# A change to a kernel

A Trainium2 kernel in Tile. Each change is traced through the code before it is run; then its result is given, and at the end why.

## The inputs

From the reference program:

~~~python
D_MODEL = 2048
BATCH = 1
SEQ = 256
DEPTH = 1
MIX_WIDTH = D_MODEL
SSM_WIDTH = MIX_WIDTH // 2
SSM_GROUP = 16
SSM_GROUPS = SSM_WIDTH // SSM_GROUP
SSM_STATE = 64
DT_MIN = 1e-3
DT_MAX = 1e-1
QK_NOPE_DIM = 128
QK_ROPE_DIM = 64
V_HEAD_DIM = 128
MLA_WIDTH = MIX_WIDTH - SSM_WIDTH
MLA_HEADS = MLA_WIDTH // V_HEAD_DIM
Q_LORA_RANK = D_MODEL // 4
KV_LORA_RANK = D_MODEL // 8
ROPE_THETA = 10000.0
Q_BLOCK = 128
IN_WIDTH = SSM_WIDTH + Q_LORA_RANK + KV_LORA_RANK + QK_ROPE_DIM
D_FF = ((8 * D_MODEL // 3 + 255) // 256) * 256
CONV_WIDTH = 3
RMS_EPS = 1e-6
kernel_name = 'hybrid_s5_mla_convffn_layer'
_first_inputs = setup_inputs
_narrow_inputs = setup_inputs
~~~

The reference program's inputs, by name, type and shape:

~~~text
x: float32 [1, 256, 2048]
positions: int32 [1, 256]
attn_norm_w: float32 [1, 2048]
w_in: float32 [1, 2048, 1856]
ssm_lambda_re: float32 [1, 64, 64]
ssm_lambda_im: float32 [1, 64, 64]
ssm_log_dt: float32 [1, 64]
ssm_b_re: float32 [1, 64, 64, 16]
ssm_b_im: float32 [1, 64, 64, 16]
ssm_c_re: float32 [1, 64, 16, 64]
ssm_c_im: float32 [1, 64, 16, 64]
ssm_d: float32 [1, 1024]
ssm_w_glu: float32 [1, 1024, 1024]
ssm_b_glu: float32 [1, 1024]
mla_q_norm_w: float32 [1, 512]
mla_w_uq: float32 [1, 512, 1536]
mla_kv_norm_w: float32 [1, 256]
mla_w_ukv: float32 [1, 256, 2048]
ssm_out_norm_w: float32 [1, 1024]
mla_out_norm_w: float32 [1, 1024]
w_out: float32 [1, 2048, 2048]
ffn_norm_w: float32 [1, 2048]
ffn_w_up: float32 [1, 2048, 11264]
ffn_conv_w: float32 [1, 3, 11264]
ffn_conv_b: float32 [1, 11264]
ffn_w_down: float32 [1, 5632, 2048]
final_norm_w: float32 [2048]
~~~

## The kernel

This version passes the check below. Parts that the changes do not touch are left out, as marked.

~~~python
import math
from contextlib import ExitStack
import numpy as np
import concourse.bass as bass
import concourse.tile as tile
from concourse import mybir
from concourse._compat import with_exitstack
from concourse.masks import make_identity
F32 = mybir.dt.float32
F32R = mybir.dt.float32r
I32 = mybir.dt.int32
AF = mybir.ActivationFunctionType
ALU = mybir.AluOpType
AX = mybir.AxisListType
PSUM = bass.MemoryType.PSUM
P = 128
STEPS = "12131330233300" + "110101101011" + "0101101010" + "111" + "1101101101101100"
T = 256
D = 2048
NPAIR = 32
EPS = 1e-6
SCALE = 192.0 ** -0.5
MAGIC = 12582912.0
# ... lines 24 to 27 left out
PIC = 3.1415925
HALF = 0.4999999
BF16 = mybir.dt.bfloat16
NEG = -(2.0 ** 126)
_PACK = [
# ... lines 33 to 38 left out
OFF = {}
# ... lines 40 to 43 left out
NPACK = _o
@with_exitstack
def layer_kernel(ctx: ExitStack, tc: tile.TileContext, pack, pos, xt, bk, w_in, w_kpe, w_uqn,
                 w_uqp, w_kn, w_v, w_glu, w_out, w_up, w_down, final_w, out):
    nc = tc.nc
    V, A, G_, PE, SP = nc.vector, nc.scalar, nc.gpsimd, nc.tensor, nc.sync
    const = ctx.enter_context(tc.tile_pool(name="const", bufs=1))
    wp = ctx.enter_context(tc.tile_pool(name="wp", bufs=3))
    r0 = ctx.enter_context(tc.tile_pool(name="r0", bufs=1, side="right"))
    psm = ctx.enter_context(tc.tile_pool(name="psm", bufs=3, space=PSUM))
    psw = ctx.enter_context(tc.tile_pool(name="psw", bufs=5, space=PSUM))
    def mm_bank():
        return psm.tile([P, 512], F32, tag="mm", name="mm")
    def wk_bank():
        return psw.tile([P, 512], F32, tag="wk", name="wk")
    def up_order(i):
        return ((0, 0), (1, 0), (0, 1), (1, 1)) if i == 0 else ((0, 0), (0, 1), (1, 0), (1, 1))
    SH, ROOM = 16, 64
    def placed(pool, shape, dtype, tag, name, sh):
        n = math.prod(shape[1:])
        t = pool.tile([P, n + ROOM], dtype, tag=tag, name=name)[:, sh:sh + n]
        if len(shape) == 2:
            return t
        names = "abc"[:len(shape) - 1]
        return t.rearrange(f"p ({' '.join(names)}) -> p {' '.join(names)}",
                           **{c: m for c, m in zip(names, shape[1:])})
    chunks = []
    u_order = [(ct, hf) for hf in range(2) for ct in range(5)] + [(ct, hf) for ct in range(5, 8) for hf in range(2)]
    KPE_AT = 8
    for i, (ct, hf) in enumerate(u_order):
        chunks.append(w_in[ct, hf])
        if i == KPE_AT:
            chunks.append(w_kpe)
    for ct in range(8, 14):
        for hf in range(2):
            chunks.append(w_in[ct, hf])
    heads_w = {"k": w_kn, "v": w_v, "qn": w_uqn, "qp": w_uqp}
    head_order = (("qn", 0), ("qn", 1), ("qp", 0), ("k", 0), ("qn", 2), ("k", 1), ("qp", 1), ("v", 0), ("qn", 3),
                  ("v", 1))
    for n, i in head_order:
        chunks.append(heads_w[n][i])
    turned = set()
    def out_chunks(half):
        for g in range(4):
            for k in range(0, 8, 2):
                turned.add(len(chunks))
                chunks.append(w_out[4 * g:4 * g + 4, half, :, 128 * k:128 * k + 256].rearrange("c p n -> p c n"))
    out_chunks(1)
    for i in range(8):
        chunks.append(w_glu[i])
    out_chunks(0)
    first_up = len(chunks)
    for i in range(44):
        for gv, hf in up_order(i):
            chunks.append(w_up[i, gv, hf])
    last_down = len(chunks) + 66
    for g in range(4):
        for i in range(22):
            chunks.append(w_down[g, i])
    raws, splits = {}, {}
    state = {"dma": 0, "prep": 0, "use": 0}
    more, extra = [], []
    PREP_AHEAD = 2
    def w_dma_to(n):
        while state["dma"] < min(n, len(chunks)):
            i = state["dma"]
            src = chunks[i]
            pool = more[0] if more and i % 5 in (1, 3) else wp
            raw = pool.tile([P, 1024], F32, tag="raw", name="raw")
            dst = raw.rearrange("p (c n) -> p c n", c=4) if i in turned else raw
            state["last"] = SP.dma_start(dst, src).ins
            raws[i] = raw
            state["dma"] += 1
    def urgent():
        return tc.high_priority(offset=200)
    def load_after(dst, src):
        with tc.issue_after(state["last"]):
            SP.dma_start(dst, src)
    def w_prep_to(n):
        while state["prep"] < min(n, len(chunks)):
            i = state["prep"]
            w_dma_to(i + 1)
            raw = raws.pop(i)
            if i == KPE_AT + 1:
                wt = wp.tile([P, 1024], F32, tag="hi", name="wt")
                V.tensor_tensor(out=wt.rearrange("p (k n) -> p k n", n=64),
                                in0=raw.rearrange("p (k n) -> p k n", n=64),
                                in1=prm("attn_w").unsqueeze(2).to_broadcast([P, 16, 64]), op=ALU.mult)
                splits[i] = (wt, None)
            else:
                if i >= last_down and (i - last_down) % 6 >= 3:
                    hi, lo = extra[(i - last_down) % 6 - 3]
                else:
                    hi = wp.tile([P, 1024], F32R, tag="hi", name="hi")
                    lo = placed(wp, [P, 1024], F32R, "lo", "lo", SH if first_up <= i < last_down - 66 else 0)
                h_, l_, r_ = hi, lo, raw
                if i in turned:
                    h_, l_ = (t.rearrange("p (k c n) -> p c k n", k=2, c=4) for t in (hi, lo))
                    r_ = raw.rearrange("p (c k n) -> p c k n", k=2, c=4)
                A.copy(h_, r_)
                V.tensor_tensor(out=l_, in0=r_, in1=h_.bitcast(F32), op=ALU.subtract)
                splits[i] = (hi, lo)
            state["prep"] += 1
            w_dma_to(i + 1 + (5 if more else 3))
    def w_next():
        i = state["use"]
        w_prep_to(i + 1 + PREP_AHEAD)
        state["use"] += 1
        return splits.pop(i)
    def mm3(ps, wh, wl, xh, xl, nk, first, last):
        for k in range(nk):
            PE.matmul(ps, wh(k), xh(k), start=(first and k == 0), stop=False)
            PE.matmul(ps, wh(k), xl(k), start=False, stop=False)
        for k in range(nk):
            PE.matmul(ps, wl(k), xh(k), start=False, stop=(last and k == nk - 1))
    def mm_wide(ps, wh, wl, xp, nk, first, last):
        n = ps.shape[-1] // 2
        for k in range(nk):
            PE.matmul(ps, wh(k), xp(k), start=(first and k == 0), stop=False)
        for k in range(nk):
            PE.matmul(ps[:, n:], wl(k), xp(k)[:, 0], start=False, stop=(last and k == nk - 1))
    def col(t, k, n=128):
        return t[:, k * n:(k + 1) * n]
    pk = const.tile([P, NPACK], F32, name="pk")
    NA0, NA1 = OFF["attn_w"][1], OFF["q_norm"][0]
    def prm(name, a=0, n=None):
        o, c = OFF[name]
        return pk[:, o + a:o + (c if n is None else a + n)]
    def quads(dtype, name):
        ts = [placed(r0, [P, 4, T], dtype, f"xh{i}", f"{name}{i}", 0) for i in range(4)]
        return lambda k: ts[k // 4][:, k % 4, :]
    xh = quads(F32R, "xh")
    xl = placed(r0, [P, 16, T], F32R, "xl", "xl", 0)
    xr = placed(r0, [P, 16, T], F32, "rA", "xr", 0)
    left1 = ExitStack()
    mid = left1.enter_context(tc.tile_pool(name="mid", bufs=1))
    cpool = left1.enter_context(tc.tile_pool(name="cpool", bufs=1))
    ssm_stack = ExitStack()
    sp = ssm_stack.enter_context(tc.tile_pool(name="sp", bufs=1))
    cA = cpool.tile([P, 2048], F32, tag="cA", name="cA")
    A.dma_start(pk[:, 0:NA0], pack[:, 0:NA0])
    spare = mid.tile([P, 2, 1024], F32R, tag="mB", name="spare")
    lead = []
    for c in range(3):
        raw = cA[:, 1024 * c:1024 * c + 1024] if c < 2 else mid.tile([P, 1024], F32, tag="mC", name="raw2")
        hl = (spare[:, 0], spare[:, 1]) if c == 0 else (wp.tile([P, 1024], F32R, tag="hi", name="hi"),
                                                        placed(wp, [P, 1024], F32R, "lo", "lo", 0))
        lead.append((raw, *hl))
    for k in range(0, 8, 2):
        SP.dma_start(xr[:, k:k + 2], xt[:, k:k + 2, :])
# ... lines 194 to 201 left out
    posi = const.tile([P, T], I32, tag="row", bufs=2, name="posi")
    epad = sp.tile([P, 8, 2, 2, 2, 16], F32, name="epad")
    clps = [sp.tile([P, 2, 4, 4, 2, 16], F32, name=f"clp{i}") for i in range(3)]
    mt = [sp.tile([P, 4, 4, 32], F32, name=f"mt{i}") for i in range(2)]
    spv = [sp.tile([P, 2, 4, 64], F32, name=f"spv{i}") for i in range(2)]
    ones = const.tile([P, P], F32, name="ones")
    V.memset(ones, 1.0)
    warm = const.tile([P, 1], F32, name="warm")
    A.activation(warm, ones[:, 0:1], AF.Square)
    wps = wk_bank()
    for _ in range(10):
        PE.matmul(wps[:, 0:128], ones, ones, start=True, stop=True)
    ident = const.tile([P, P], F32, name="ident")
    make_identity(nc, ident)
    eps_t = const.tile([P, 1], F32, name="eps_t")
    G_.memset(eps_t, EPS)
    eps4_t = const.tile([P, 1], F32, name="eps4_t")
    G_.memset(eps4_t, 4.0 * EPS)
    hpi = const.tile([P, 1], F32, name="hpi")
    G_.memset(hpi, math.pi / 2.0)
    mask = const.tile([P, P], BF16, name="mask")
    G_.memset(mask, 0.0)
    G_.affine_select(out=mask, in_=mask, pattern=[[-1, P]], compare_op=ALU.is_ge, fill=NEG,
                     base=0, channel_multiplier=1)
    identb = const.tile([P, P], BF16, name="identb")
    G_.tensor_copy(identb, ident)
    for t in [epad] + clps + mt + spv:
        G_.memset(t, 0.0)
    def flip(dst, src):
        for d, s in zip(dst, src):
            PE.transpose(d, s, ident)
    def tok_sums(parts, ps=None):
        ps = wk_bank() if ps is None else ps
        for h in range(2):
            for i, a in enumerate(parts):
                PE.matmul(ps[:, h:h + 1], a[:, 128 * h:128 * h + 128], ones[:, 0:1], start=(i == 0),
                          stop=(i == len(parts) - 1))
        return ps[:, 0:2]
    def tok_rsqrt(ps, n, eps=None):
        r = const.tile([P, 2], F32, tag="rtok", bufs=6, name="rtok")
        A.activation(r, ps, AF.Sqrt, bias=eps_t if eps is None else eps, scale=1.0 / n)
        V.reciprocal(out=r, in_=r)
        return r
    def tok_rows(r):
        ps = wk_bank()
        for h in range(2):
            PE.matmul(ps[:, 128 * h:128 * h + 128], r[:, h:h + 1].to_broadcast([P, P]), ident,
                      start=True, stop=True)
        return ps[:, :T]
    def split_scaled(hi, lo, src, w):
        A.activation(hi, src, AF.Copy, scale=w)
        V.scalar_tensor_tensor(out=lo, in0=src, scalar=w, in1=hi.bitcast(F32), op0=ALU.mult, op1=ALU.subtract)
    def x_prep(k0, n):
        for k in range(k0, k0 + n):
            split_scaled(xh(k), xl[:, k, :], xr[:, k, :], prm("attn_w", k, 1))
    xss = const.tile([P, 2, 4], F32, name="xss")
    def x_squares(g):
        for h in range(2):
            ps = wk_bank()
            flip([ps[:, 128 * c:128 * c + 128] for c in range(4)],
                 [xr[:, 4 * g + c, 128 * h:128 * h + 128] for c in range(4)])
            sq = sp.tile([P, 512], F32, tag="tv", bufs=2, name="sq")
            A.activation(sq, ps, AF.Square, accum_out=xss[:, h, g:g + 1])
    rx = const.tile([P, T], F32, name="rx")
    def wrap(dst, src, k):
        V.tensor_scalar(out=k, in0=src, scalar1=INV2PI, scalar2=MAGIC, op0=ALU.mult, op1=ALU.add)
        V.tensor_scalar(out=k, in0=k, scalar1=-MAGIC, scalar2=None, op0=ALU.add)
        yield
        V.scalar_tensor_tensor(out=dst, in0=k, scalar=-C1, in1=src, op0=ALU.mult, op1=ALU.add)
        V.scalar_tensor_tensor(out=dst, in0=k, scalar=-C2, in1=dst, op0=ALU.mult, op1=ALU.add)
        yield
        V.scalar_tensor_tensor(out=dst, in0=k, scalar=-C3, in1=dst, op0=ALU.mult, op1=ALU.add)
        V.tensor_scalar(out=dst, in0=dst, scalar1=PIC, scalar2=-PIC, op0=ALU.min, op1=ALU.max)
        yield
    NA = 288
    NW = NA + T
    cosT = const.tile([P, T], F32, name="cosT")
    sinT = const.tile([P, T], F32, name="sinT")
    pp = sp.tile([P, 2, 2, 128], F32, name="pp")
    wkk = sp.tile([P, 2, 2, 128], F32, name="wkk")
    r4 = sp.tile([P, 32], F32, name="r4")
    trn, trh, trl = (sp.tile([P, 32], F32, name=n) for n in ("trn", "trh", "trl"))
    iof = sp.tile([P, 64], F32, name="iof")
    def ssm_setup():
        big1 = mid.tile([P, 2048], F32, tag="mC", name="big1")
        big2 = placed(cpool, [P, 3072], F32, "cx", "big2", 0)
        used = [0, 0]
        def small(n):
            i = 0 if n > 500 and used[0] + n <= 2048 else 1
            t = (big1, big2)[i][:, used[i]:used[i] + n]
            used[i] += n
            assert used[1] <= 3072
            return t
        ang, angr, sn, cn = (small(NW) for _ in range(4))
        dt, lrdt, th, thr = (small(160) for _ in range(4))
        mag = small(NA)
        A.activation(dt, prm("log_dt"), AF.Exp)
        V.tensor_copy(ang[:, NA:], posi)
        V.tensor_scalar(out=ang[:, NA:], in0=ang[:, NA:], scalar1=prm("invf"), scalar2=None, op0=ALU.mult)
        V.tensor_tensor(out=lrdt, in0=prm("lam_re"), in1=dt, op=ALU.mult)
        V.tensor_tensor(out=th, in0=prm("lam_im"), in1=dt, op=ALU.mult)
        yield
        yield from wrap(thr, th, small(160))
        V.tensor_tensor(out=ang[:, 0:160].rearrange("p (l q) -> p l q", l=5),
                        in0=thr[:, 0:32].unsqueeze(1).to_broadcast([P, 5, 32]),
                        in1=prm("lpow").unsqueeze(2).to_broadcast([P, 5, 32]), op=ALU.mult)
        V.tensor_scalar(out=ang[:, 160:288], in0=thr[:, 32:160], scalar1=prm("kpow"), scalar2=None, op0=ALU.mult)
        for l in range(5):
            A.activation(mag[:, 32 * l:32 * l + 32], lrdt[:, 0:32], AF.Exp, scale=float(l))
        A.activation(mag[:, 160:288], lrdt[:, 32:160], AF.Exp, scale=prm("kpow"))
        yield
        yield from wrap(angr, ang, small(NW))
        phi = angr[:, 128:160]
        V.tensor_scalar(out=trn, in0=phi, scalar1=INV2PI, scalar2=None, op0=ALU.mult)
# ... lines 316 to 331 left out
        yield
        kr, ki = ar[:, 160:288], ai[:, 160:288]
        A.copy(wkk[:, 0, 0], kr)
        A.copy(wkk[:, 0, 1], ki)
        A.activation(wkk[:, 1, 0], ki, AF.Copy, scale=-1.0)
        A.copy(wkk[:, 1, 1], kr)
        lr, li = prm("lam_re", 0, 32), prm("lam_im", 0, 32)
        nr, den, t1, zr, zi = (small(32) for _ in range(5))
        ni = ai[:, 32:64]
        V.tensor_scalar(out=nr, in0=ar[:, 32:64], scalar1=-1.0, scalar2=None, op0=ALU.add)
        V.tensor_tensor(out=den, in0=lr, in1=lr, op=ALU.mult)
        V.tensor_tensor(out=t1, in0=li, in1=li, op=ALU.mult)
        V.tensor_tensor(out=den, in0=den, in1=t1, op=ALU.add)
        V.reciprocal(out=den, in_=den)
        yield
        V.tensor_tensor(out=zr, in0=nr, in1=lr, op=ALU.mult)
        V.tensor_tensor(out=t1, in0=ni, in1=li, op=ALU.mult)
        V.tensor_tensor(out=zr, in0=zr, in1=t1, op=ALU.add)
        V.tensor_tensor(out=zr, in0=zr, in1=den, op=ALU.mult)
        V.tensor_tensor(out=zi, in0=ni, in1=lr, op=ALU.mult)
        V.tensor_tensor(out=t1, in0=nr, in1=li, op=ALU.mult)
        V.tensor_tensor(out=zi, in0=zi, in1=t1, op=ALU.subtract)
        V.tensor_tensor(out=zi, in0=zi, in1=den, op=ALU.mult)
        yield
        pt = small(128).rearrange("p (q l) -> p q l", l=4)
        arv = ar[:, 0:128].rearrange("p (l q) -> p q l", l=4)
        aiv = ai[:, 0:128].rearrange("p (l q) -> p q l", l=4)
        zrb = zr.unsqueeze(2).to_broadcast([P, 32, 4])
        zib = zi.unsqueeze(2).to_broadcast([P, 32, 4])
        def pv(s, c):
            return pp[:, s, c].rearrange("p (q l) -> p q l", l=4)
        V.tensor_tensor(out=pv(0, 0), in0=arv, in1=zrb, op=ALU.mult)
        V.tensor_tensor(out=pt, in0=aiv, in1=zib, op=ALU.mult)
        V.tensor_tensor(out=pv(0, 0), in0=pv(0, 0), in1=pt, op=ALU.subtract)
        V.tensor_tensor(out=pv(0, 1), in0=arv, in1=zib, op=ALU.mult)
        yield
        V.tensor_tensor(out=pt, in0=aiv, in1=zrb, op=ALU.mult)
        V.scalar_tensor_tensor(out=pv(0, 1), in0=pv(0, 1), scalar=-1.0, in1=pt, op0=ALU.mult, op1=ALU.subtract)
        A.copy(pp[:, 1, 0], pp[:, 0, 1])
        V.tensor_scalar(out=pp[:, 1, 1], in0=pp[:, 0, 0], scalar1=-1.0, scalar2=None, op0=ALU.mult)
        io = sp.tile([P, 64], I32, name="io")
        G_.iota(io, pattern=[[1, 64]], base=0, channel_multiplier=0)
        G_.tensor_copy(iof, io)
        yield
    tabs = {}
    def ssm_table(b):
        if b == 0:
            tabs["t"] = placed(r0, [P, 2, NPAIR, 64], F32, "rA", "tabc", 0)
        tcos, tsin = tabs["t"][:, 0], tabs["t"][:, 1]
        def tb(name):
            return sp.tile([P, 8, 64], F32, tag="tv" if b % 2 else "tp", bufs=2, name=name)
        bs_ = slice(8 * b, 8 * b + 8)
        iob = iof.unsqueeze(1).to_broadcast([P, 8, 64])
        f, g, kk = tsin[:, 8 * b:8 * b + 8, :], tcos[:, 8 * b:8 * b + 8, :], tb("kk")
        for dst, part in ((kk, trn), (f, trh), (g, trl)):
            G_.tensor_tensor(out=dst, in0=iob, in1=part[:, bs_].unsqueeze(2).to_broadcast([P, 8, 64]), op=ALU.mult)
        yield
        V.tensor_scalar(out=kk, in0=kk, scalar1=MAGIC, scalar2=None, op0=ALU.add)
        V.tensor_scalar(out=kk, in0=kk, scalar1=-MAGIC, scalar2=None, op0=ALU.add)
        V.tensor_tensor(out=f, in0=f, in1=kk, op=ALU.subtract)
        yield
        V.tensor_tensor(out=f, in0=f, in1=g, op=ALU.add)
        V.tensor_scalar(out=f, in0=f, scalar1=HALF, scalar2=-HALF, op0=ALU.min, op1=ALU.max)
        yield
        A.activation(g, f, AF.Abs)
        A.activation(f, f, AF.Sin, scale=2.0 * math.pi)
        A.activation(g, g, AF.Sin, bias=hpi, scale=-2.0 * math.pi)
        yield
    bks, gms = {}, {}
    def ssm_load(b):
        if b < 8:
            t = sp.tile([P, 1024], F32, tag="bkt", bufs=3, name="bkt")
            load_after(t, bk[b])
            bks[b] = t
    def ssm_in_products(b):
        bkt = bks[b][:, 0:512].rearrange("p (s n h) -> p s n h", s=2, h=16)
        e1 = sp.tile([P, 2, 16, 16], F32, tag="tv", bufs=2, name="e1")
        e2 = sp.tile([P, 2, 16, 16], F32, tag="tv", bufs=2, name="e2")
        for s, e in ((0, e1), (1, e2)):
            V.tensor_tensor(out=e, in0=bkt[:, s].unsqueeze(1).to_broadcast([P, 2, 16, 16]),
                            in1=wkk[:, s, :, 16 * b:16 * b + 16].unsqueeze(3).to_broadcast([P, 2, 16, 16]),
                            op=ALU.mult)
        ev1 = e1.rearrange("p c (q g f) h -> p (c q) g f h", q=4, g=2)
        ev2 = e2.rearrange("p c (q g f) h -> p (c q) g f h", q=4, g=2)
        for g in range(2):
            V.tensor_tensor(out=epad[:, :, g, :, g, :], in0=ev1[:, :, g], in1=ev2[:, :, g], op=ALU.add)
    def ssm_in_mats(b):
        gm = sp.tile([P, 2, 4, 128], F32, tag="gm", bufs=2, name="gm")
        V.transpose(out=gm.rearrange("p c q m -> p (c q m)"),
                    in_=epad.rearrange("p a g f e h -> p (a g f e h)"))
        gms[b] = gm
    def ssm_out_mats(b, c):
# ... lines 424 to 426 left out
        m1 = sp.tile([P, 4, 4, 16], F32, tag="tm", bufs=2, name="m1")
        m2 = sp.tile([P, 4, 4, 16], F32, tag="tm", bufs=2, name="m2")
        for s, m in ((0, m1), (1, m2)):
            G_.tensor_tensor(
                out=m, in0=ci[:, s].unsqueeze(2).to_broadcast([P, 4, 4, 16]),
                in1=pp[:, s, c].rearrange("p (q l) -> p q l", l=4)[:, cb, :].unsqueeze(3)
                .to_broadcast([P, 4, 4, 16]), op=ALU.mult)
        G_.tensor_tensor(out=m1, in0=m1, in1=m2, op=ALU.add)
        for g in range(2):
            hp = slice(64 * g, 64 * g + 64)
            A.copy(clp[hp, c, :, :, g, :], m1[hp])
    uT = mid.tile([P, 8, T], F32, tag="mB", name="uT")
    u4_ = [None]
    def ssm_spread(c0):
        if c0 == 0:
            u4_[0] = mid.tile([P, 8, 4, 64], F32, tag="mC", name="u4")
        cs_ = slice(c0, c0 + 4)
        for q in range(4):
            for j in range(4):
                A.copy(u4_[0][32 * j:32 * j + 32, cs_, q, :], uT[32 * q:32 * q + 32, cs_, 64 * j:64 * j + 64])
            yield
    psvs, psks, yT = {}, {}, [None]
    def ssm_v(b):
        gm = gms.pop(b)
        psv = wk_bank().rearrange("p (c q i) -> p c q i", c=2, q=4)
        for c in range(2):
            for q in range(4):
                for g in range(2):
                    hp = slice(64 * g, 64 * g + 64)
                    PE.matmul(psv[hp, c, q], gm[:, c, q, hp], u4_[0][:, b, q, :], start=True, stop=True)
        psvs[b] = psv
    def ssm_k(b):
        clp = clps[b % 3]
        bsp = bks[b][:, 512:768].rearrange("p (c q n) -> p c q n", c=2, q=4)
        pk4 = wk_bank().rearrange("p (q n) -> p q n", q=4)
        for q in range(0, 4, 2):
            for c in range(2):
                for o in range(2):
                    PE.matmul(pk4[32 * o:32 * o + 32, q, :], bsp[:, c, q + o],
                              clp[:, c, q + o].rearrange("p l g h -> p (l g h)"),
                              start=(c == 0), stop=(c == 1))
        psks[b] = pk4
    def ssm_m(b):
        pk4 = psks.pop(b)
        ddt = bks.pop(b)[:, 768:896].rearrange("p (q n) -> p q n", q=4)
        m = mt[b % 2]
        for o in range(2):
            op_ = slice(32 * o, 32 * o + 32)
            diag = pk4[op_, 0:4:2, 0:32]
            V.tensor_tensor(out=diag, in0=diag, in1=ddt[op_, o:4:2], op=ALU.add)
        for j in range(4):
            jp = slice(32 * j, 32 * j + 32)
            for o in range(2):
                A.copy(m[jp, o:4:2, j:4, :], pk4[32 * o:32 * o + 32, 0:4:2, 0:32 * (4 - j)])
    BC = [P, 2, 4, 64]
    shs = {}
    def ssm_rot(b):
# ... lines 484 to 486 left out
        d0 = sp.tile(BC, F32, tag="d0", name="d0")
        A.copy(d0, r4[:, qs].unsqueeze(1).unsqueeze(3).to_broadcast(BC))
        G_.memset(d0[:, :, :, 0:1], 0.0)
        cb = tcos[:, qs, :].unsqueeze(1).to_broadcast(BC)
        sb = tsin[:, qs, :].unsqueeze(1).to_broadcast(BC)
        ta = sp.tile(BC, F32, tag="tv", bufs=2, name="ta")
        tb = sp.tile(BC, F32, tag="tv", bufs=2, name="tb")
# ... lines 494 to 497 left out
        sh = sp.tile(BC, F32, tag="sh", name="sh")
        def fl(t):
            return t.rearrange("p c q i -> p (c q i)")
# ... lines 501 to 503 left out
    def ssm_back(b):
        sh, cb, sb = shs.pop(b)
        tc_ = sp.tile(BC, F32, tag="tp", bufs=2, name="tc_")
        td = sp.tile(BC, F32, tag="tp", bufs=2, name="td")
        G_.tensor_tensor(out=tc_, in0=sh, in1=cb, op=ALU.mult)
        G_.tensor_tensor(out=td, in0=sh, in1=sb, op=ALU.mult)
        s = spv[b % 2]
        G_.tensor_tensor(out=s[:, 0, :, 1:64], in0=tc_[:, 0, :, 0:63], in1=td[:, 1, :, 0:63], op=ALU.subtract)
        G_.tensor_tensor(out=s[:, 1, :, 1:64], in0=td[:, 0, :, 0:63], in1=tc_[:, 1, :, 0:63], op=ALU.add)
    def ssm_y(b):
        if b == 0:
            yT[0] = mid.tile([P, 8, T], F32, tag="mB", name="yT")
# ... lines 516 to 518 left out
        for j in range(4):
            for t in range(3):
                for q in range(4):
                    w = m[:, q, j] if t == 0 else clp[:, t - 1, q, j].rearrange("p g h -> p (g h)")
                    PE.matmul(psy[32 * q:32 * q + 32, j], w, u4_[0][:, b, q, :] if t == 0 else s[:, t - 1, q, :],
                              start=(t == 0), stop=(t == 2))
        A.activation(yT[0][:, b].rearrange("p (i j) -> p j i", j=4), psy, AF.Gelu_apprx_tanh)
# ... lines 526 to 548 left out
    slots = [int(c) for c in STEPS]
    def pace():
        bg_step(slots.pop(0))
    def bg_step(n=1):
        for _ in range(n):
            while bg:
                try:
                    next(bg[0])
                    break
                except StopIteration:
                    bg.pop(0)
    def bg_finish():
        while bg:
            bg_step()
    def lead_chunks():
        for k in range(0, 8, 2):
            x_prep(k, 2)
            w = slice(128 * k, 128 * k + 256)
            for raw, hi, lo in lead:
                A.copy(hi[:, w], raw[:, w])
                V.tensor_tensor(out=lo[:, w], in0=raw[:, w], in1=hi[:, w].bitcast(F32), op=ALU.subtract)
            for c, (raw, hi, lo) in enumerate(lead):
                mm3(ups[c], lambda q: col(hi, k + q), lambda q: col(lo, k + q), lambda q: xh(k + q),
                    lambda q: xl[:, k + q, :], 2, k == 0, False)
    def u_pre(i):
        if i == 3:
            load_after(pk[:, NA0:NA1], pack[:, NA0:NA1])
            load_after(posi, pos.partition_broadcast(P))
        elif i == 5:
            ssm_load(0)
            ssm_load(1)
        elif i == 8:
            load_after(pk[:, NA1:], pack[:, NA1:])
    def u_background():
        yield from ssm_setup()
        ssm_out_mats(0, 0)
        ssm_in_products(0)
        yield
        ssm_out_mats(0, 1)
        ssm_in_mats(0)
        set_up.append(True)
        yield
        gs = [ssm_table(b) for b in range(4)]
        for _ in range(4):
            for g in gs:
                next(g)
            yield
        while not u_done:
            yield
        for c in (0, 4):
            for _ in ssm_spread(c):
                pass
            yield
        yield from ssm_main()
    def in_chunk(ps, hf):
        wh, wl = w_next()
        mm3(ps, lambda k: col(wh, k), lambda k: col(wl, k),
            lambda k: xh(8 * hf + k), lambda k: xl[:, 8 * hf + k, :], 8, hf == 0, hf == 1)
    kpe = const.tile([P, T], F32, name="kpe")
    kp = cA[:, 0:T]
    kps = cA[:, T:2 * T]
    def kpe_chunk():
        w, _ = w_next()
        kb = [wk_bank()[64 * o:64 * o + 64, :T] for o in range(2)]
        for k in range(0, 16, 2):
            for o in range(2):
                PE.matmul(kb[o], col(w, k + o, 64), xr[:, k + o, :], start=(k == 0), stop=(k == 14))
        with urgent():
            for o in range(2):
# ... lines 618 to 623 left out
    def kpe_turn():
        G_.tensor_tensor(out=kp, in0=kp, in1=cosT, op=ALU.mult)
        G_.tensor_tensor(out=kps, in0=kps, in1=sinT, op=ALU.mult)
        G_.tensor_tensor(out=kpe, in0=kp, in1=kps, op=ALU.add)
    ups = {c: mm_bank()[:, :T] for c in range(3)}
    done = []
# ... lines 630 to 632 left out
    x_prep(8, 8)
    bg.append(u_background())
    for i, (ct, hf) in enumerate(u_order):
        if i < 3:
            continue
        u_pre(i)
        if ct not in ups:
            ups[ct] = (wk_bank if ct in (3, 4) else mm_bank)()[:, :T]
        in_chunk(ups[ct], hf)
        if hf == 1:
            done.append(ct)
        for g in {3: (0, 1), 4: (2,), 5: (3,)}.get(i, ()):
            x_squares(g)
        if i == 6:
            xs = const.tile([P, 2], F32, tag="rtok", bufs=6, name="xs")
# ... lines 648 to 663 left out
    kpe_turn()
    u_done.append(True)
    chl = placed(cpool, [P, 12, T], F32R, "cx", "chl", 3 * SH)
    ch, cl = chl[:, 0:6], chl[:, 6:12]
    qpt = cpool.tile([P, 4, T], F32, name="qpt")
    csq = cA[:, 2 * T:8 * T].rearrange("p (c t) -> p c t", t=T)
    def c_tile(i, ps, w):
        split_scaled(ch[:, i], cl[:, i], ps, w)
        A.activation(csq[:, i], ps, AF.Square)
    def c_norm():
# ... lines 674 to 680 left out
        V.tensor_tensor(out=rc.rearrange("p (a h) -> p a h", a=2), in0=rc.rearrange("p (a h) -> p a h", a=2),
                        in1=rx_tok.unsqueeze(1).to_broadcast([P, 2, 2]), op=ALU.mult)
        yield
        A.copy(rkb, tok_rows(rkv))
# ... lines 685 to 687 left out
    rkb = const.tile([P, T], F32, name="rkb")
    rx2, rc = (const.tile([P, 4], F32, name=n) for n in ("rx2", "rc"))
    rqs, rqn = (const.tile([P, 2], F32, name=n) for n in ("rqs", "rqn"))
# ... lines 691 to 695 left out
    def after_chunk():
        for g in gens:
            with urgent():
                next(g, None)
        pace()
    for ct in range(8, 14):
        ps = mm_bank()[:, :T]
        for hf in range(2):
            in_chunk(ps, hf)
            after_chunk()
        with urgent():
            if ct < 12:
                c_tile(ct - 8, ps, prm("q_norm", ct - 8, 1))
            else:
                c_tile(ct - 8, ps, prm("kv_norm", ct - 12, 1))
        if ct == 13:
            gens.append(c_norm())
    qk = [placed(r0, [P, 2, 2, T], F32, f"xh{i}", f"qk{i}", 0) for i in range(4)]
    qv = placed(r0, [P, 12, T], F32, "xl", "qv", 0)
    qpe = qv[:, 0:4]
    vt = qv[:, 4:12].rearrange("p (a b) t -> p a (b t)", a=2)
    def k_chunk(i):
        wh, wl = w_next()
        for t2 in range(2):
            ps = mm_bank().rearrange("p (a t) -> p a t", a=2)
            for a in range(2):
                o = (2 * t2 + a) * 2
                mm3(ps[:, a], lambda k: col(wh, o + k), lambda k: col(wl, o + k),
                    lambda k: ch[:, 4 + k, :], lambda k: cl[:, 4 + k, :], 2, True, True)
            h = 4 * i + 2 * t2
            with urgent():
                V.tensor_tensor(out=qk[h // 2][:, 1], in0=ps, in1=rkb.unsqueeze(1).to_broadcast([P, 2, T]),
                                op=ALU.mult)
    def v_chunk(i):
        wh, wl = w_next()
        for tt in range(2):
            ps = mm_bank()
            ts_ = slice(128 * tt, 128 * tt + 128)
            for k in range(2):
                PE.matmul(ps, ch[:, 4 + k, ts_], col(wh, k, 512), start=(k == 0), stop=False)
                PE.matmul(ps, cl[:, 4 + k, ts_], col(wh, k, 512), start=False, stop=False)
                PE.matmul(ps, ch[:, 4 + k, ts_], col(wl, k, 512), start=False, stop=(k == 1))
            with urgent():
                A.activation(vt[:, tt, 512 * i:512 * i + 512], ps, AF.Copy, scale=rkv[:, tt:tt + 1])
    def q_tiles():
        wh, wl = w_next()
        ps = mm_bank().rearrange("p (a t) -> p a t", a=2)
        for a in range(2):
            mm3(ps[:, a], lambda k: col(wh, 4 * a + k), lambda k: col(wl, 4 * a + k),
                lambda k: ch[:, k, :], lambda k: cl[:, k, :], 4, True, True)
        return ps
    def qn_chunk(i):
        ps = q_tiles()
        with urgent():
            A.copy(qk[i][:, 0], ps)
    def qp_chunk(i):
        ps = q_tiles()
        with urgent():
            t1, t2 = qpt[:, 0:2], qpt[:, 2:4]
            V.tensor_tensor(out=t1, in0=ps, in1=cosT.unsqueeze(1).to_broadcast([P, 2, T]), op=ALU.mult)
            for q in range(4):
                A.copy(t2[32 * q:32 * q + 32], ps[32 * (q ^ 1):32 * (q ^ 1) + 32])
            V.tensor_tensor(out=t2, in0=t2, in1=sinT.unsqueeze(1).to_broadcast([P, 2, T]), op=ALU.mult)
            V.tensor_tensor(out=qpe[:, 2 * i:2 * i + 2, :], in0=t1, in1=t2, op=ALU.add)
    att = ExitStack()
    pp_ = att.enter_context(tc.tile_pool(name="pp_", bufs=1, side="right"))
    scr = cpool.tile([P, 2048], F32, tag="cA", name="scr")
# ... lines 763 to 765 left out
    def scratch(kind):
        o, n = ring[kind]
        turn[kind] ^= 1
        o += n * turn[kind]
        return scr[:, o:o + n]
    macc = const.tile([P, T], F32, tag="row", bufs=2, name="macc")
    sacc = const.tile([P, T], F32, tag="row", bufs=2, name="sacc")
    def acc_sq(acc, sq, first):
        if first:
            G_.tensor_copy(acc, sq)
        else:
            G_.tensor_tensor(out=acc, in0=acc, in1=sq, op=ALU.add)
    def head_scores(h):
# ... lines 779 to 784 left out
        mx = pp_.tile([P, 2], F32, tag="mx", bufs=3, name="mx")
# ... lines 786 to 788 left out
        p = pp_.tile([P, 384], F32, tag="p", bufs=3, name="p")
        sm = pp_.tile([P, 2], F32, tag="sm", bufs=3, name="sm")
# ... lines 791 to 795 left out
    def head_values(h, p, sm):
        V.reciprocal(out=sm, in_=sm)
        A.activation(p[:, 0:256], p[:, 0:256], AF.Copy, scale=sm[:, 0:1])
        A.activation(p[:, 256:384], p[:, 256:384], AF.Copy, scale=sm[:, 1:2])
        pt = wk_bank()
        for src, dst in ((256, 0), (0, 128), (128, 256)):
            PE.transpose(pt[:, dst:dst + 128], p[:, src:src + 128], ident)
        pts = scratch("pts")
        A.copy(pts, pt[:, 0:384])
        return pts
    def head_out(h, pts):
        po = wk_bank()[:, :T]
        PE.matmul(po, vt[:, 0, 128 * h:128 * h + 128], pts[:, 0:256], start=True, stop=False)
        PE.matmul(po[:, 128:256], vt[:, 1, 128 * h:128 * h + 128], pts[:, 256:384], start=False, stop=True)
        sq = scratch("sq")
        A.activation(sq, po, AF.Square)
        acc_sq(macc, sq, h == 0)
        if h % 2 == 0:
            ym[h // 2] = placed(r0, [P, 2, 2, T], F32R, f"xh{h // 2}", f"ym{h // 2}", SH)
        split_scaled(ym[h // 2][:, 0, h % 2], ym[h // 2][:, 1, h % 2], po, prm("mla_norm", h, 1))
    sc, tr = {}, {}
    def head_step(what):
        h = int(what[1])
        if what[0] == "s":
            sc[h] = head_scores(h)
        elif what[0] == "v":
            tr[h] = head_values(h, *sc.pop(h))
        else:
            head_out(h, tr.pop(h))
    chunk_of = {"k": k_chunk, "v": v_chunk, "qn": qn_chunk, "qp": qp_chunk}
    after = {3: "s0", 4: "s1", 5: "s2 v0", 6: "s3 v1", 7: "s4 o0 v2 o1", 8: "s5 v3 o2 s6 v4 o3", 9: "s7 v5 o4"}
# ... lines 827 to 835 left out
    att.close()
    hT = placed(r0, [P, 16, T], F32, "xl", "hT", 0)
    for c in range(0, 16, 4):
        load_after(hT[:, c:c + 4, :], xt[:, c:c + 4, :])
    hg = hT.rearrange("p (g c) t -> p g (c t)", g=4).rearrange("p g (h n) -> p g h n", h=2)
    def out_token(ps, src, i):
        wh, wl = w_next()
        for h in range(2):
            ts_ = slice(128 * h, 128 * h + 128)
            for s, (c, w) in enumerate(((0, wh), (1, wh), (0, wl))):
                for k in range(2):
                    PE.matmul(ps[h], src(c, 2 * i + k, ts_), col(w, k, 512), start=(i == 0 and s == 0 and k == 0),
                              stop=(i == 3 and s == 2 and k == 1))
    for g in range(4):
        ps = [mm_bank() for _ in range(2)]
        for i in range(4):
            out_token(ps, lambda c, k, ts_: ym[k // 2][:, c, k % 2, ts_], i)
            if g == 0 and i == 1:
                rm = tok_rsqrt(tok_sums([macc]), 1024)
            if i == (2 if g == 0 else 0):
                xs = [wk_bank() for _ in range(2)]
                for h in range(2):
# ... lines 858 to 868 left out
    ysp = left1.enter_context(tc.tile_pool(name="ysp", bufs=1))
    ys = ysp.tile([P, 2, 8, T], F32R, name="ys")
    yt = yT[0]
    yhl = placed(r0, [P, 2, 8, T], F32R, "rA", "yhl", 0)
    hb = const.tile([P, 8], F32, name="hb")
    V.tensor_scalar(out=hb, in0=prm("b_glu"), scalar1=0.5, scalar2=None, op0=ALU.mult)
# ... lines 875 to 878 left out
    for ct in range(8):
        wh, wl = w_next()
        ps = mm_bank()[:, :T]
        mm3(ps, lambda k: col(wh, k), lambda k: col(wl, k), lambda k: yhl[:, 0, k, :], lambda k: yhl[:, 1, k, :],
            8, True, True)
        sg = scratch("t")
# ... lines 885 to 889 left out
        split_scaled(ys[:, 0, ct, :], ys[:, 1, ct, :], sg, prm("ssm_norm", ct, 1))
    x2a = [placed(r0, [P, 2, 2, T], F32R, f"xh{i}", f"x2{i}", SH) for i in range(4)]
    x2b = placed(r0, [P, 8, 2, T], F32R, "rA", "x2b", SH)
    def x2(k):
        return x2a[k // 2][:, k % 2] if k < 8 else x2b[:, k - 8]
    hsq = const.tile([P, 2, 4], F32, name="hsq")
    def x2_turn(g):
        for c in range(0, 4, 2):
            ps = wk_bank().rearrange("p (c h t) -> p c h t", c=2, h=2)
            flip([ps[:, j, h] for j in range(2) for h in range(2)],
                 [hg[:, g, h, 128 * (c + j):128 * (c + j) + 128] for j in range(2) for h in range(2)])
            for j in range(2):
                k = 4 * g + c + j
                split_scaled(x2(k)[:, 0], x2(k)[:, 1], ps[:, j].rearrange("p h t -> p (h t)"),
                             prm("ffn_norm", k, 1))
    for g in range(4):
        ps = [mm_bank() for _ in range(2)]
        for i in range(4):
            out_token(ps, lambda c, k, ts_: ys[:, c, k, ts_], i)
            if g == 0 and i == 3:
                rs = tok_rsqrt(tok_sums([sacc]), 1024, eps4_t)
            if i == 0 and g > 0:
                x2_turn(g - 1)
        for h in range(2):
            V.scalar_tensor_tensor(out=hg[:, g, h], in0=ps[h], scalar=rs[:, h:h + 1], in1=hg[:, g, h],
                                   op0=ALU.mult, op1=ALU.add)
        for h in range(2):
            A.activation(scr[:, 512 * (h + 2):512 * (h + 2) + 512], hg[:, g, h], AF.Square,
                         accum_out=hsq[:, h, g:g + 1])
    left1.close()
    fp = ctx.enter_context(tc.tile_pool(name="fp", bufs=2))
    r2 = const.tile([P, T], F32, tag="row", bufs=2, name="r2")
    hp_ = ctx.enter_context(tc.tile_pool(name="hp_", bufs=1))
    more.append(ctx.enter_context(tc.tile_pool(name="wx", bufs=2)))
    hp_.tile([P, 3 * SH], F32, name="ahead")
    hid = [hp_.tile([P, 44, T], F32R, name=f"hid{i}") for i in range(2)]
    abuf = [fp.tile([P, 2, T + 2], F32, name=f"abuf{i}", bufs=1) for i in range(2)]
    for t in abuf:
        G_.memset(t[:, :, 0:2], 0.0)
    for i in range(44):
        pgv = [mm_bank(), wk_bank()]
        a = abuf[i % 2]
        for gv, hf in up_order(i):
            wh, wl = w_next()
            mm_wide(pgv[gv], lambda k: col(wh, k), lambda k: col(wl, k), lambda k: x2(8 * hf + k), 8,
                    hf == 0, hf == 1)
            if i == gv == hf == 0:
                x2_turn(3)
            if hf == 1:
                t = fp.tile([P, T], F32, tag=f"cv{gv}", name="low")
                A.copy(t, pgv[gv][:, T:])
                V.tensor_tensor(out=a[:, gv, 2:T + 2], in0=pgv[gv][:, 0:T], in1=t, op=ALU.add)
        if i == 0:
            hs = const.tile([P, 2], F32, tag="rtok", bufs=6, name="hs")
            V.reduce_sum(out=hs, in_=hsq, axis=AX.X)
            A.copy(r2, tok_rows(tok_rsqrt(hs, D)))
        V.tensor_tensor(out=a[:, :, 2:T + 2], in0=a[:, :, 2:T + 2], in1=r2.unsqueeze(1).to_broadcast([P, 2, T]),
                        op=ALU.mult)
        cv = []
        for gv in range(2):
            ch_ = 44 * gv + i
            t = fp.tile([P, T], F32, tag=f"cv{gv}", name="cv")
            A.activation(t, a[:, gv, 2:T + 2], AF.Identity, bias=prm("conv_b", ch_, 1),
                         scale=prm("conv_w", 176 + ch_, 1))
            V.scalar_tensor_tensor(out=t, in0=a[:, gv, 1:T + 1], scalar=prm("conv_w", 88 + ch_, 1), in1=t,
                                   op0=ALU.mult, op1=ALU.add)
            V.scalar_tensor_tensor(out=t, in0=a[:, gv, 0:T], scalar=prm("conv_w", ch_, 1), in1=t,
                                   op0=ALU.mult, op1=ALU.add)
            cv.append(t)
        A.activation(cv[0], cv[0], AF.Silu)
        G_.tensor_tensor(out=cv[0], in0=cv[0], in1=cv[1], op=ALU.mult)
        A.copy(hid[0][:, i, :], cv[0])
        G_.tensor_tensor(out=hid[1][:, i, :], in0=cv[0], in1=hid[0][:, i, :].bitcast(F32), op=ALU.subtract)
    A.activation(warm, hid[1][:, 43, 0:1].bitcast(F32), AF.Sqrt, bias=eps_t, scale=0.0)
    ho = placed(r0, [P, 2, D], F32, "rA", "ho", 0)
    fw = []
    def ho_load():
        hv = hT.rearrange("p (g c) t -> p g (c t)", g=4).rearrange("p g (h c a i) -> p h a g c i", h=2, c=4, a=4)
        for h in range(2):
            for a in range(4):
                G_.tensor_copy(ho[:, h, 512 * a:512 * a + 512].rearrange("p (g c i) -> p g c i", g=4, c=4),
                               hv[:, h, a])
    def ho_more():
        for i in range(2):
            t = placed(r0, [P, 1024], F32, f"xh{i}", f"fw{i}", 0)
            load_after(t, final_w[1024 * i:1024 * i + 1024].partition_broadcast(P))
            fw.extend([t[:, 0:512], t[:, 512:1024]])
        xw = placed(r0, [P, 4, 1024], F32R, "xl", "xw", SH)
        extra.extend([(xw[:, 0], xw[:, 1]), (xw[:, 2], xw[:, 3])])
        extra.append(tuple(placed(r0, [P, 1024], F32R, f"xh{i}", f"xw{i}", SH) for i in (2, 3)))
    ssq = const.tile([P, 2, 5], F32, name="ssq")
    rf = const.tile([P, 2, 2], F32, name="rf")
    def down(ps, h, i, w, c0=0, n=512):
        ts_ = slice(128 * h, 128 * h + 128)
        for s, (x, wk) in enumerate(((0, 0), (1, 0), (0, 1))):
            for k in range(2):
                PE.matmul(ps[:, 0:n], hid[x][:, 2 * i + k, ts_], w[wk][:, 512 * k + c0:512 * k + c0 + n],
                          start=(i == 0 and s == 0 and k == 0), stop=(i == 21 and s == 2 and k == 1))
    def down_done(ps, h, g, c0=0, n=512):
        t = ho[:, h, 512 * g + c0:512 * g + c0 + n]
        V.tensor_tensor(out=t, in0=t, in1=ps[:, 0:n], op=ALU.add)
        sq = fp.tile([P, 512], F32, tag="ot", name="fsq")
        j = g + (c0 > 0)
        A.activation(sq[:, 0:n], t, AF.Square, accum_out=ssq[:, h, j:j + 1])
        if j < 3:
            V.tensor_tensor(out=t, in0=t, in1=fw[g], op=ALU.mult)
    def finish(h, m):
# ... lines 997 to 1002 left out
        for c0, n, eng, q in ((0, 512, V, SP), (512, 512, A, A), (1536, 512, V, SP), (1024, 512, A, A)):
            t = ho[:, h, c0:c0 + n]
            if c0 == 1536:
                V.scalar_tensor_tensor(out=t, in0=t, scalar=r, in1=fw[3], op0=ALU.mult, op1=ALU.mult)
            elif eng is A:
                A.activation(t, t, AF.Copy, scale=r)
            else:
                V.tensor_scalar(out=t, in0=t, scalar1=r, scalar2=None, op0=ALU.mult)
            q.dma_start(out[128 * h:128 * h + 128, c0:c0 + n], t)
    LAG = 3
    for g in range(4):
        last = g == 3
        ps = mm_bank()
        parts = [(wk_bank(), c0, 256) for c0 in (0, 256)] if last else [(wk_bank(), 0, 512)]
        kept = {}
        def second(part, i):
            bank, c0, n = part
            down(bank, 1, i, kept[i], c0, n)
        for i in range(22):
            kept[i] = w_next()
            down(ps, 0, i, kept[i])
            if not last:
                second(parts[0], i)
                kept.pop(i)
            elif LAG <= i < 21:
                for part in parts:
                    second(part, i - LAG)
# ... lines 1030 to 1042 left out
def _layout(inp):
    f = np.float32
    def a(n):
        return np.ascontiguousarray(inp[n])
    def tile_rows(v):
        return v.reshape(-1, P).T
    lam = {}
    for n, v in (("lam_re", a("ssm_lambda_re")[0]), ("lam_im", a("ssm_lambda_im")[0]),
# ... lines 1051 to 1053 left out
        lam[n] = np.concatenate([s, np.tile(k, (4, 1))], axis=1)
    cols = {
# ... lines 1056 to 1061 left out
        "lpow": np.tile(np.arange(5, dtype=f), (P, 1)),
        "kpow": np.repeat(np.arange(4, 0, -1, dtype=f), 32)[:, None],
        "invf": np.tile((f(10000.0) ** (-np.arange(0, 64, 2, dtype=f) / f(64))).astype(f), 4)[:, None],
        "sgn": np.tile(np.repeat(np.array([-1, 1], f), 32), 2)[:, None],
    }
    pack = np.concatenate([cols[n] for n, _ in _PACK], axis=1).astype(f, copy=False)
    cri = np.stack([a("ssm_c_re")[0], a("ssm_c_im")[0]])
    bri = np.stack([a("ssm_b_re")[0], a("ssm_b_im")[0]])
    bk = np.zeros((8, P, 1024), f)
    kt = bri.reshape(2, 8, 4, 4, 32, 16).transpose(1, 4, 0, 2, 3, 5).reshape(8, 1, 32, 512)
    bk[:, :, :512] = np.tile(kt, (1, 4, 1, 1)).reshape(8, P, 512)
# ... lines 1073 to 1102 left out
def kernel(**inputs):
# ... lines 1104 to 1107 left out
    for name, v in _layout(inputs):
        v = np.ascontiguousarray(v)
        arrays[f"in_{name}_dram"] = v
        args.append(nc.dram_tensor(f"in_{name}_dram", v.shape, mybir.dt.from_np(v.dtype),
                                   kind="ExternalInput").ap())
    args.append(nc.dram_tensor("out_0_dram", (T, D), F32, kind="ExternalOutput").ap())
# ... lines 1114 to 1119 left out
~~~

## The check

Each version is built for the chip and then run in the instruction-level simulator with its race detector on. The run must end, and the outputs must be finite and agree with the reference within bounds. A version can fail by a data race, a semaphore race, a deadlock, NaN or inf, wrong values, a read of memory that it has not written, or a refusal by the build. The simulator fills memory that was never written with NaN and refuses most reads of bytes that still belong to an earlier tile. Tile gives a tile its slot at its first write; tiles of one tag take their slots in the order in which the code first writes them, while other ready work may be reordered; a deadlock over slots is found when the kernel is built.

## Change 1, to the kernel above

~~~diff
--- before.py
+++ after.py
@@ -135,7 +135,7 @@
                     hi, lo = extra[(i - last_down) % 6 - 3]
                 else:
                     hi = wp.tile([P, 1024], F32R, tag="hi", name="hi")
-                    lo = placed(wp, [P, 1024], F32R, "lo", "lo", SH if first_up <= i < last_down - 66 else 0)
+                    lo = placed(wp, [P, 1024], F32R, "lo", "lo", 8 * ((i - first_up) % 8 if first_up <= i < last_down - 66 else 0))
                 h_, l_, r_ = hi, lo, raw
                 if i in turned:
                     h_, l_ = (t.rearrange("p (k c n) -> p c k n", k=2, c=4) for t in (hi, lo))
@@ -281,7 +281,7 @@
     wkk = sp.tile([P, 2, 2, 128], F32, name="wkk")
     r4 = sp.tile([P, 32], F32, name="r4")
     trn, trh, trl = (sp.tile([P, 32], F32, name=n) for n in ("trn", "trh", "trl"))
-    iof = sp.tile([P, 64], F32, name="iof")
+    iof_ = []
     def ssm_setup():
         big1 = mid.tile([P, 2048], F32, tag="mC", name="big1")
         big2 = placed(cpool, [P, 3072], F32, "cx", "big2", 0)
@@ -353,7 +353,7 @@
         V.tensor_tensor(out=zi, in0=zi, in1=t1, op=ALU.subtract)
         V.tensor_tensor(out=zi, in0=zi, in1=den, op=ALU.mult)
         yield
-        pt = small(128).rearrange("p (q l) -> p q l", l=4)
+        pt = sp.tile([P, 128], F32, tag="io", name="pt").rearrange("p (q l) -> p q l", l=4)
         arv = ar[:, 0:128].rearrange("p (l q) -> p q l", l=4)
         aiv = ai[:, 0:128].rearrange("p (l q) -> p q l", l=4)
         zrb = zr.unsqueeze(2).to_broadcast([P, 32, 4])
@@ -371,7 +371,8 @@
         V.tensor_scalar(out=pp[:, 1, 1], in0=pp[:, 0, 0], scalar1=-1.0, scalar2=None, op0=ALU.mult)
         io = sp.tile([P, 64], I32, name="io")
         G_.iota(io, pattern=[[1, 64]], base=0, channel_multiplier=0)
-        G_.tensor_copy(iof, io)
+        iof_.append(sp.tile([P, 128], F32, tag="io", name="iof")[:, 0:64])
+        G_.tensor_copy(iof_[0], io)
         yield
     tabs = {}
     def ssm_table(b):
@@ -381,7 +382,7 @@
         def tb(name):
             return sp.tile([P, 8, 64], F32, tag="tv" if b % 2 else "tp", bufs=2, name=name)
         bs_ = slice(8 * b, 8 * b + 8)
-        iob = iof.unsqueeze(1).to_broadcast([P, 8, 64])
+        iob = iof_[0].unsqueeze(1).to_broadcast([P, 8, 64])
         f, g, kk = tsin[:, 8 * b:8 * b + 8, :], tcos[:, 8 * b:8 * b + 8, :], tb("kk")
         for dst, part in ((kk, trn), (f, trh), (g, trl)):
             G_.tensor_tensor(out=dst, in0=iob, in1=part[:, bs_].unsqueeze(2).to_broadcast([P, 8, 64]), op=ALU.mult)
@@ -576,6 +577,7 @@
             load_after(posi, pos.partition_broadcast(P))
         elif i == 5:
             ssm_load(0)
+        elif i == 14:
             ssm_load(1)
         elif i == 8:
             load_after(pk[:, NA1:], pack[:, NA1:])
@@ -929,10 +931,18 @@
     for i in range(44):
         pgv = [mm_bank(), wk_bank()]
         a = abuf[i % 2]
+        pair = []
         for gv, hf in up_order(i):
-            wh, wl = w_next()
-            mm_wide(pgv[gv], lambda k: col(wh, k), lambda k: col(wl, k), lambda k: x2(8 * hf + k), 8,
-                    hf == 0, hf == 1)
+            if i < 22:
+                wh, wl = w_next()
+                mm_wide(pgv[gv], lambda k: col(wh, k), lambda k: col(wl, k), lambda k: x2(8 * hf + k), 8,
+                        hf == 0, hf == 1)
+            elif hf == 0:
+                pair = [w_next(), w_next()]
+                for k in range(16):
+                    PE.matmul(pgv[gv], col(pair[k // 8][0], k % 8), x2(k), start=(k == 0), stop=False)
+                for k in range(16):
+                    PE.matmul(pgv[gv][:, T:], col(pair[k // 8][1], k % 8), x2(k)[:, 0], start=False, stop=(k == 15))
             if i == gv == hf == 0:
                 x2_turn(3)
             if hf == 1:
~~~

### Trace

1. The diff, hunk by hunk.
 - `w_prep_to`: the shift of the `lo` view inside its padded `wp` tile becomes `8 * ((i - first_up) % 8 ...)` for the up chunks.
 - `iof = sp.tile(...)` becomes an empty list `iof_`.
 - `pt` leaves `small(128)` and becomes an `sp` tile `[P, 128]` F32 with `tag="io"`.
 - `iof` becomes an `sp` tile `[P, 128]` F32 with `tag="io"`, made after `io`; the copy writes its first 64 columns.
 - `ssm_table` reads `iof_[0]`.
 - `ssm_load(1)` moves from `i == 5` to `i == 14`.
 - The up loop, for `i >= 22`, takes two weight chunks at once and issues all 16 high matmuls before the 16 low ones, in the same PSUM banks.

2. The `lo` shift. Could the view leave its tile? `placed` makes `[P, n + ROOM]`, 1024 + 64 = 1088 columns, and slices `sh:sh + n`. The shift runs 0, 8, ..., 56. At 56 the slice ends at 1080, below 1088. The range test: `last_down = len(chunks) + 66` is taken after 176 up chunks, so `last_down - 66` is `first_up + 176` and the test selects exactly the up chunks. Every start is a multiple of 32 bytes. Writer `V.tensor_tensor(out=l_, ...)` and reader `col(wl, k)` use the same stored view, so no padding column is read. Earlier chunks get 0, as they did. This hunk closes.

3. `pt` in its new place. Its tile is F32 `[P, 128]`, viewed as (32, 4), the same shape as before. First write: `V.tensor_tensor(out=pt, in0=aiv, in1=zib, ...)`. Read by the subtract into `pv(0, 0)`, rewritten with `aiv * zrb`, and read last by the `V.scalar_tensor_tensor(out=pv(0, 1), ..., in1=pt, ...)`. All on VectorE, with a write before each read. After that last read its slot can be given back. `small` loses 128 columns of use, which only lowers `used[1]` against the assert. Part of `ssm_setup` is left out, but `pt` is created in printed lines.

4. Which tiles share the tag? `sp` is opened with `bufs=1`. `pt` and the new `iof` name `tag="io"` outright. `io = sp.tile([P, 64], I32, name="io")` gives no tag; the default is the variable's name, and here both variable and `name` are `io`. The kernel's own use fits a default taken from the name: `clps` and `mt` have bufs 1, yet stay alive side by side under names such as `clp0`, `clp1`. So `io` falls under tag `io` as well. Three tiles, one slot, sized to the largest: 512 bytes per partition.

5. The three tiles walked through that slot. First writes in code order: `pt` (VectorE multiply), `io` (`G_.iota`), `iof` (`G_.tensor_copy`).
 - `pt` takes the slot at its multiply and is released after the `scalar_tensor_tensor`. Nothing before that needs `io`.
 - `io` gets the slot at `G_.iota(io, ...)`, once `pt` is released. That order has no cycle.
 - `iof` gets its slot at its first write, `G_.tensor_copy(iof_[0], io)`. The slot belongs to `io` until every accessor of `io` has finished. The accessors are the iota and this very `tensor_copy`, which reads `io`.
 So the copy cannot start before `iof` has the slot, and the slot cannot be free before the copy has ended.

6. Is there another way out of that wait? A second slot would open it, but no `bufs=` is given on any of the three calls and the pool has one. Reordering other ready work does not help, since the cycle is one instruction waiting on its own completion. The `[:, 0:64]` slice does not help either: the slot is given to the whole tile. In the earlier version `iof` had its own name and thus its own slot, so the copy had separate source and destination tiles. The wait is unsatisfiable on every schedule, and Tile finds it while building.

7. Remaining uses of `iof`. `iob = iof_[0]...` is evaluated in `ssm_table`, whose generators are first advanced after `yield from ssm_setup()`, so the list is filled by then. Nothing in the printed part of the old name remains. This would be sound if the slot were obtained.

8. `ssm_load(1)`. The branches compare `i` with 3, 5, 14 and 8, all disjoint; `u_order` has 16 entries, so `i == 14` occurs. Before `u_done` the printed background uses only `bks[0]`, in `ssm_in_products(0)` and `ssm_out_mats(0, ...)`; `bks[1]` can be needed only in `ssm_main`, which starts after `while not u_done`. `ssm_main` is left out, but it cannot run before trip 14. Tag `bkt` has three slots, and the first writes remain in order 0, 1.

9. The up loop, values. For `i >= 22`, `up_order` gives (0,0), (0,1), (1,0), (1,1), and chunks were appended in that order. At `gv = 0, hf = 0`, `pair` gets chunks for halves 0 and 1; `pair[k // 8]` with `k % 8` matches `x2(k)`, k from 0 to 15. The first matmul covers all 512 columns with `start=True`, setting the bank's bits on all of them; the low matmuls add on columns 256 to 511. The `k == 15` stop is last. At `hf == 1` nothing is issued and the drain `A.copy(t, pgv[gv][:, T:])` follows all 32 matmuls. The sum is the same set of products in another order.

10. The up loop, slots. Could taking two chunks exhaust the three `hi` slots? Chunk u's `w_next` prepares to u+2, the second to u+3, so u+3 wants a fourth `hi` while u is still to be read in code. Chunk u's readers need only u and u+1, both already placed, plus a PSUM bank whose drain comes from an earlier trip. So the matmuls can run, u is released, and `A.copy` for u+3 gets its slot. Tighter, but no cycle shows in the dependencies.

11. Weighing. The shift, the moved load and the regrouped matmuls carry the right data. The `io` tag is certain: `tensor_copy` reads the tile whose only slot its output must have. It is met when the kernel is built, before any value is computed. The small doubt left is whether the untagged `io` shares the explicit tag. The forecast is a deadlock over slots at build.

Verdict before the run: it deadlocks (chance of passing: 5 in 100).

### Result

The version deadlocked.

~~~text
DeadlockException: Deadlock detected!
Tile d0_1479 (needed by I-1480, InstTensorCopy from kernel.py::489) is waiting for a slot of tag 'd0' (without tag= or offset=, a tile's tag is its name) of pool 'sp' (bufs=1); all of that tag's slots are held by d0_1240.
Tile iof_680 (needed by I-681, InstTensorCopy from kernel.py::375) is waiting for a slot of tag 'io' of pool 'sp' (bufs=1); all of that tag's slots are held by io_678.
Tile m2_1847 (needed by I-1849, InstTensorTensor from kernel.py::431) is waiting for a slot of tag 'tm' of pool 'sp' (bufs=2); all of that tag's slots are held by m1_1725, m1_1846.
Tile bkt_1698 (needed by I-1699, InstDMACopy from kernel.py::121) is waiting for a slot of tag 'bkt' (without tag= or offset=, a tile's tag is its name) of pool 'sp' (bufs=3); all of that tag's slots are held by bkt_1142, bkt_1381, bkt_908.
Tile hi_2023 (needed by I-2025, InstTensorCopy from kernel.py::143) is waiting for a slot of tag 'hi' (without tag= or offset=, a tile's tag is its name) of pool 'wp' (bufs=3); all of that tag's slots are held by hi_1777, hi_1853, hi_1966.
Tile raw_2027 (needed by I-2028, InstDMACopy from kernel.py::114) is waiting for a slot of tag 'raw' (without tag= or offset=, a tile's tag is its name) of pool 'wp' (bufs=3); all of that tag's slots are held by raw_1781, raw_1857, raw_1970.
Tile mm_1986 (needed by I-1987, InstMatmult from kernel.py::155) is waiting for a slot of tag 'mm' (without tag= or offset=, a tile's tag is its name) of pool 'psm' (bufs=3); all of that tag's slots are held by mm_1783, mm_1797, mm_1972.
If the tiles on a line above must be live at the same time, raise bufs= for their tag or give some of them another tag.
  line 1124, in kernel: with tile.TileContext(nc, schedule_with_timeline_sim=True) as tc:
~~~

## Trying a fix

Steps 4 and 5 found it: `iof_680`, needed by I-681 at line 375, waits for tag `io` of `sp` (bufs=1), held by `io_678`, which that copy reads. The repair must place `io` in another slot; tag `tm` is first used afterwards and adds no space.

~~~diff
--- before.py
+++ after.py
@@ -370,5 +370,5 @@
         A.copy(pp[:, 1, 0], pp[:, 0, 1])
         V.tensor_scalar(out=pp[:, 1, 1], in0=pp[:, 0, 0], scalar1=-1.0, scalar2=None, op0=ALU.mult)
-        io = sp.tile([P, 64], I32, name="io")
+        io = sp.tile([P, 64], I32, tag="tm", name="io")
         G_.iota(io, pattern=[[1, 64]], base=0, channel_multiplier=0)
         iof_.append(sp.tile([P, 128], F32, tag="io", name="iof")[:, 0:64])
~~~

`pt` and `iof` keep the `io` slot in turn, while `io` takes one `tm` slot and gives it back after the copy, before `m1` and `m2` need both. Its 256 bytes fit in the 1024 of `tm`, so `sp` does not grow. The other waits look like consequences of this one. The remaining risk is a fault it hid: the paired up chunks on three `hi` slots, or a left-out use of `bks[1]`. Chance of passing: 88 in 100.

The patched version was refused by the build.

~~~text
AssertionError: In a pool, same tags must have the same bufs, align_bytes and offset, but bufs 2 != 1 or align_bytes 32 != 32 or offset None != None for tm
  line 552, in pace: bg_step(slots.pop(0))
  line 557, in bg_step: next(bg[0])
  line 586, in u_background: ssm_out_mats(0, 0)
  line 428, in ssm_out_mats: m1 = sp.tile([P, 4, 4, 16], F32, tag="tm", bufs=2, name="m1")
~~~

### A second try, on top of the first

The first try named the right fault, but its patch fell short: the build stopped before slots were given out. Its line makes `io` under tag `tm` of `sp` without `bufs=`, so the tag took the pool's count of 1. `ssm_out_mats(0, 0)` then makes `m1` under `tm` with `bufs=2` (line 428), and the assertion reports `bufs 2 != 1`; `align_bytes` and offset agree. The wait of `iof` on `io` still needs two different slots, because `G_.tensor_copy(iof_[0], io)` reads one tile and writes the other. A repair has to state `bufs=2` on `io` too. The other printed tiles of `tm`, `m1` and `m2`, both state it. `pt` and `iof` name tag `io` alike without `bufs=`, so no such mismatch remains there.

~~~diff
--- before.py
+++ after.py
@@ -370,5 +370,5 @@
         A.copy(pp[:, 1, 0], pp[:, 0, 1])
         V.tensor_scalar(out=pp[:, 1, 1], in0=pp[:, 0, 0], scalar1=-1.0, scalar2=None, op0=ALU.mult)
-        io = sp.tile([P, 64], I32, tag="tm", name="io")
+        io = sp.tile([P, 64], I32, tag="tm", bufs=2, name="io")
         G_.iota(io, pattern=[[1, 64]], base=0, channel_multiplier=0)
         iof_.append(sp.tile([P, 128], F32, tag="io", name="iof")[:, 0:64])
~~~

With `bufs=2` on all three, tag `tm` keeps its two slots of 1024 bytes and the assertion holds. `io` takes one slot and frees it after the copy, before `m1` and `m2` are both live; `iof` waits only for `pt`. `sp` needs no more space than in the first kernel. The paired up chunks on three `hi` slots and the later `ssm_load(1)` stay untested; both traced clean. Chance of passing: 90 in 100.

The patched version passed the check.

The run confirms that slots, build and values hold for the whole version; it was not run on a chip. The patch cures the fault and keeps every part of the change; `io` now delays reuse of one `tm` slot until its copy ends. The regrouped matmuls and the later load were not tested alone. "The repair must place `io` in another slot" and "A repair has to state `bufs=2`" are too strong: moving `iof` to its own tag also separates the two.

## Why change 1 failed

The deciding rule is that source and destination of an instruction are both live while it runs, so a copy cannot first write a tile whose only slot its own source holds. It follows from Tile giving a slot at the first write and freeing it after the last access, together with the rule, printed in the message, that an untagged tile's tag is its name.

Before the change, `iof` and `io` had different names, hence one slot each.

The first try's run adds a second rule: within a pool, all tiles of one tag must have the same `bufs`, `align_bytes` and offset, where a `bufs` left out takes the pool's count.

On a chip. The build stops while the instructions are being ordered, so no program exists and nothing reaches a chip.

The trace in hindsight. Step 5 decided it, resting on the default tag in step 4. Both hold.

Recounted: 56 + 1024 = 1080, below 1088; 44 × 4 = 176 up chunks, and `last_down - 66` is `first_up + 176`; `u_order` has 10 + 6 = 16 entries.

The doubt left in step 11 is settled by the message. Step 4 had inferred the default tag from `clps` and `mt`; its words "the default is the variable's name" are loose, since the message gives the tile's name, and here the two agree.

Steps 2, 8, 9 and 10 cleared the other hunks, and the patched version keeps those lines and passes. Step 8 touched the left-out `ssm_main` but closed on the printed `while not u_done`. Step 3 noted the left-out part of `ssm_setup`. The trace named no second fault, and the patched version showed none.

To carry over. When a change gives tiles an explicit tag in a pool with `bufs=1`, check it against the names of untagged tiles in that pool, and check that neither the instruction that first writes a tile of the tag, nor one that depends on it, still uses an earlier tile of the tag. A tile that joins an existing tag must also have that tag's `bufs`, and has to state it where it differs from the pool's count.
